# Placeholder instructions that carry the semaphore chain for unsplit weight granules in layer 0

A Trainium2 kernel in raw Bass, reviewed for correctness before it was run.

## The reference

~~~python
import jax, jax.numpy as jnp
from jax import lax
import numpy as np
D_MODEL = 2048
BATCH = 1
SEQ = 256
DEPTH = 2
N_MIXERS = 2
NORM_EPS = 1e-6
ATT_HEADS = 16
ATT_HEAD_DIM = D_MODEL // ATT_HEADS
ATT_WIDTH = ATT_HEADS * ATT_HEAD_DIM
MOBA_BLOCK = 256
MOBA_TOPK = 3
MOBA_QCHUNK = 16
ROPE_THETA = 10000.0
MLSTM_HEADS = 8
MLSTM_V_WIDTH = 2 * D_MODEL
MLSTM_V_DIM = MLSTM_V_WIDTH // MLSTM_HEADS
MLSTM_QK_DIM = MLSTM_V_DIM // 2
MLSTM_QK_WIDTH = MLSTM_HEADS * MLSTM_QK_DIM
MLSTM_CONV = 4
MLSTM_CHUNK = 64
MLSTM_IN_WIDTH = 2 * MLSTM_QK_WIDTH + 3 * MLSTM_V_WIDTH + 2 * MLSTM_HEADS
kernel_name = "hybrid_moba_mlstm_adaln"
def rms_norm(x, w):
    xf = x.astype(jnp.float32)
    y = xf * lax.rsqrt(jnp.mean(xf * xf, axis=-1, keepdims=True) + NORM_EPS)
    return (y * w.astype(jnp.float32)).astype(x.dtype)
def rope(x):
    S, D = x.shape[1], x.shape[-1]
    half = D // 2
    inv = ROPE_THETA ** (-jnp.arange(half, dtype=jnp.float32) / half)
    ang = jnp.arange(S, dtype=jnp.float32)[:, None] * inv[None, :]
    cos = jnp.cos(ang)[None, :, None, :]
    sin = jnp.sin(ang)[None, :, None, :]
    xf = x.astype(jnp.float32)
    x1, x2 = xf[..., :half], xf[..., half:]
    return jnp.concatenate([x1 * cos - x2 * sin, x2 * cos + x1 * sin], axis=-1).astype(x.dtype)
def moba_attention(q, k, v):
    B, H, S, D = q.shape
    BS, QC = MOBA_BLOCK, MOBA_QCHUNK
    nb = -(-S // BS)
    pad = nb * BS - S
    kb = jnp.pad(k, ((0, 0), (0, 0), (0, pad), (0, 0))).reshape(B, H, nb, BS, D)
    vb = jnp.pad(v, ((0, 0), (0, 0), (0, pad), (0, 0))).reshape(B, H, nb, BS, D)
    k_mean = jnp.mean(kb.astype(jnp.float32), axis=3)
    q_blk = jnp.arange(S) // BS
    gate = jnp.einsum('bhsd,bhnd->bhsn', q.astype(jnp.float32), k_mean)
    past = jnp.arange(nb)[None, :] < q_blk[:, None]
    gate = jnp.where(past, gate, -jnp.inf)
    topk = min(MOBA_TOPK, nb)
    _, sel = lax.top_k(gate, topk)
    sel_ok = sel < q_blk[:, None]
    nq = S // QC
    scale = D ** -0.5
    def to_chunks(a):
        a = a.reshape(B, H, nq, QC, *a.shape[3:])
        return jnp.moveaxis(a, 2, 0)
    def chunk_fn(args):
        q_c, sel_c, ok_c, c_idx = args
        t0 = c_idx * QC
        blk = t0 // BS
        k_own = lax.dynamic_index_in_dim(kb, blk, axis=2, keepdims=False)
        v_own = lax.dynamic_index_in_dim(vb, blk, axis=2, keepdims=False)
        s_own = jnp.einsum('bhqd,bhkd->bhqk', q_c, k_own).astype(jnp.float32) * scale
        q_pos = t0 + jnp.arange(QC)
        k_pos = blk * BS + jnp.arange(BS)
        s_own = jnp.where(k_pos[None, :] <= q_pos[:, None], s_own, -jnp.inf)
        flat = sel_c.reshape(B, H, QC * topk)[:, :, :, None, None]
        k_sel = jnp.take_along_axis(kb, flat, axis=2).reshape(B, H, QC, topk, BS, D)
        v_sel = jnp.take_along_axis(vb, flat, axis=2).reshape(B, H, QC, topk, BS, D)
        s_sel = jnp.einsum('bhqd,bhqrkd->bhqrk', q_c, k_sel).astype(jnp.float32) * scale
        s_sel = jnp.where(ok_c[..., None], s_sel, -jnp.inf).reshape(B, H, QC, topk * BS)
        p = jax.nn.softmax(jnp.concatenate([s_own, s_sel], axis=-1), axis=-1)
        p_own = p[..., :BS].astype(v.dtype)
        p_sel = p[..., BS:].reshape(B, H, QC, topk, BS).astype(v.dtype)
        return (jnp.einsum('bhqk,bhkd->bhqd', p_own, v_own)
                + jnp.einsum('bhqrk,bhqrkd->bhqd', p_sel, v_sel))
    out = lax.map(chunk_fn, (to_chunks(q), to_chunks(sel), to_chunks(sel_ok), jnp.arange(nq)))
    return jnp.moveaxis(out, 0, 2).reshape(B, H, S, D)
def moba_branch(h, w_in, q_norm_w, k_norm_w, w_out):
    B, S, _ = h.shape
    proj = h @ w_in
    q, k, v, z = jnp.split(proj, 4, axis=-1)
    shp = (B, S, ATT_HEADS, ATT_HEAD_DIM)
    q = rope(rms_norm(q.reshape(shp), q_norm_w))
    k = rope(rms_norm(k.reshape(shp), k_norm_w))
    v = v.reshape(shp)
    o = moba_attention(q.transpose(0, 2, 1, 3), k.transpose(0, 2, 1, 3), v.transpose(0, 2, 1, 3))
    o = o.transpose(0, 2, 1, 3).reshape(B, S, ATT_WIDTH)
    return (o * jax.nn.silu(z)) @ w_out
def causal_depthwise_conv(x, w):
    K, C = w.shape
    return lax.conv_general_dilated(
        x, w[:, None, :].astype(x.dtype), window_strides=(1,), padding=[(K - 1, 0)],
        dimension_numbers=('NWC', 'WIO', 'NWC'), feature_group_count=C)
def mlstm_chunkwise(q, k, v, i_pre, f_pre):
    B, H, S, dk = q.shape
    dv = v.shape[-1]
    L = MLSTM_CHUNK
    nc = S // L
    q = q.astype(jnp.float32)
    k = k.astype(jnp.float32) * (dk ** -0.5)
    v = v.astype(jnp.float32)
    log_f = jax.nn.log_sigmoid(f_pre.astype(jnp.float32))
    i_pre = i_pre.astype(jnp.float32)
    def chunks(a):
        return jnp.moveaxis(a.reshape(B, H, nc, L, *a.shape[3:]), 2, 0)
    causal = jnp.tril(jnp.ones((L, L), dtype=bool))
    def step(carry, xs):
        C, n, m = carry
        qc, kc, vc, ic, lfc = xs
        b = jnp.cumsum(lfc, axis=-1)
        log_inter = b + m[..., None]
        log_D = b[..., :, None] - b[..., None, :] + ic[..., None, :]
        log_D = jnp.where(causal, log_D, -jnp.inf)
        m_t = jnp.maximum(log_inter, jnp.max(log_D, axis=-1))
        w_inter = jnp.exp(log_inter - m_t)
        s_qk = jnp.einsum('bhtd,bhsd->bhts', qc, kc) * jnp.exp(log_D - m_t[..., None])
        num = (w_inter[..., None] * jnp.einsum('bhtd,bhde->bhte', qc, C)
               + jnp.einsum('bhts,bhse->bhte', s_qk, vc))
        den = w_inter * jnp.einsum('bhtd,bhd->bht', qc, n) + jnp.sum(s_qk, axis=-1)
        h = num / jnp.maximum(jnp.abs(den), jnp.exp(-m_t))[..., None]
        b_L = b[..., -1]
        log_s = b_L[..., None] - b + ic
        m_new = jnp.maximum(b_L + m, jnp.max(log_s, axis=-1))
        decay = jnp.exp(b_L + m - m_new)
        ws = jnp.exp(log_s - m_new[..., None])
        C_new = decay[..., None, None] * C + jnp.einsum('bhs,bhsd,bhse->bhde', ws, kc, vc)
        n_new = decay[..., None] * n + jnp.einsum('bhs,bhsd->bhd', ws, kc)
        return (C_new, n_new, m_new), h
    init = (jnp.zeros((B, H, dk, dv), jnp.float32), jnp.zeros((B, H, dk), jnp.float32),
            jnp.zeros((B, H), jnp.float32))
    _, hs = lax.scan(step, init, (chunks(q), chunks(k), chunks(v), chunks(i_pre), chunks(log_f)))
    return jnp.moveaxis(hs, 0, 2).reshape(B, H, S, dv)
def mlstm_branch(h, w_in, gate_b, conv_w, norm_w, w_out):
    B, S, _ = h.shape
    H, dk, dv = MLSTM_HEADS, MLSTM_QK_DIM, MLSTM_V_DIM
    proj = h @ w_in
    o1 = 2 * MLSTM_QK_WIDTH
    o2 = o1 + MLSTM_V_WIDTH
    o3 = o2 + MLSTM_V_WIDTH
    o4 = o3 + MLSTM_V_WIDTH
    qk = jax.nn.silu(causal_depthwise_conv(proj[..., :o1], conv_w))
    q = qk[..., :MLSTM_QK_WIDTH].reshape(B, S, H, dk).transpose(0, 2, 1, 3)
    k = qk[..., MLSTM_QK_WIDTH:].reshape(B, S, H, dk).transpose(0, 2, 1, 3)
    v = proj[..., o1:o2].reshape(B, S, H, dv).transpose(0, 2, 1, 3)
    o_gate = jax.nn.sigmoid(proj[..., o2:o3])
    z = proj[..., o3:o4]
    gates = proj[..., o4:].astype(jnp.float32) + gate_b.astype(jnp.float32)
    i_pre = gates[..., :H].transpose(0, 2, 1)
    f_pre = gates[..., H:].transpose(0, 2, 1)
    hc = mlstm_chunkwise(q, k, v, i_pre, f_pre)
    hc = hc.transpose(0, 2, 1, 3).astype(h.dtype)
    hn = rms_norm(hc, norm_w.reshape(H, dv)).reshape(B, S, MLSTM_V_WIDTH)
    return (hn * o_gate * jax.nn.silu(z)) @ w_out
def setup_inputs(seed: int = 0) -> dict:
    key = jax.random.key(seed)
    ks = jax.random.split(key, 16)
    d = D_MODEL
    n_att = (DEPTH + 1) // 2
    n_ml = DEPTH // 2
    nrm = jax.random.normal
    x = nrm(ks[0], (BATCH, SEQ, d), jnp.float32)
    c = nrm(ks[1], (BATCH, d), jnp.float32)
    norm_w = 1.0 + 0.02 * nrm(ks[2], (DEPTH, d), jnp.float32)
    ada_w = nrm(ks[3], (DEPTH, d, 3 * d), jnp.float32) * d ** -0.5
    ada_b = 0.02 * nrm(ks[4], (DEPTH, 3 * d), jnp.float32)
    att_w_in = nrm(ks[5], (n_att, d, 4 * ATT_WIDTH), jnp.float32) * d ** -0.5
    att_q_norm = 1.0 + 0.02 * nrm(ks[6], (n_att, ATT_HEAD_DIM), jnp.float32)
    att_k_norm = 1.0 + 0.02 * nrm(ks[7], (n_att, ATT_HEAD_DIM), jnp.float32)
    att_w_out = nrm(ks[8], (n_att, ATT_WIDTH, d), jnp.float32) * ATT_WIDTH ** -0.5
    mlstm_w_in = nrm(ks[9], (n_ml, d, MLSTM_IN_WIDTH), jnp.float32) * d ** -0.5
    i_bias = 0.1 * nrm(ks[10], (n_ml, MLSTM_HEADS), jnp.float32)
    f_bias = 3.0 + 3.0 * jax.random.uniform(ks[11], (n_ml, MLSTM_HEADS), jnp.float32)
    mlstm_gate_b = jnp.concatenate([i_bias, f_bias], axis=-1)
    mlstm_conv_w = nrm(ks[12], (n_ml, MLSTM_CONV, 2 * MLSTM_QK_WIDTH), jnp.float32) * MLSTM_CONV ** -0.5
    mlstm_norm_w = 1.0 + 0.02 * nrm(ks[13], (n_ml, MLSTM_V_WIDTH), jnp.float32)
    mlstm_w_out = nrm(ks[14], (n_ml, MLSTM_V_WIDTH, d), jnp.float32) * MLSTM_V_WIDTH ** -0.5
    return {"x": x, "c": c, "norm_w": norm_w, "ada_w": ada_w, "ada_b": ada_b,
            "att_w_in": att_w_in, "att_q_norm": att_q_norm, "att_k_norm": att_k_norm,
            "att_w_out": att_w_out, "mlstm_w_in": mlstm_w_in, "mlstm_gate_b": mlstm_gate_b,
            "mlstm_conv_w": mlstm_conv_w, "mlstm_norm_w": mlstm_norm_w, "mlstm_w_out": mlstm_w_out}
def reference(x, c, norm_w, ada_w, ada_b, att_w_in, att_q_norm, att_k_norm, att_w_out,
              mlstm_w_in, mlstm_gate_b, mlstm_conv_w, mlstm_norm_w, mlstm_w_out):
    cond = jax.nn.silu(c)
    for layer in range(DEPTH):
        mod = cond @ ada_w[layer] + ada_b[layer]
        shift, scale, gate = jnp.split(mod, 3, axis=-1)
        h = rms_norm(x, norm_w[layer]) * (1.0 + scale[:, None, :]) + shift[:, None, :]
        j = layer // N_MIXERS
        if layer % N_MIXERS == 0:
            y = moba_branch(h, att_w_in[j], att_q_norm[j], att_k_norm[j], att_w_out[j])
        else:
            y = mlstm_branch(h, mlstm_w_in[j], mlstm_gate_b[j], mlstm_conv_w[j],
                             mlstm_norm_w[j], mlstm_w_out[j])
        x = x + gate[:, None, :] * y
    return x
_drawn_inputs = setup_inputs
def setup_inputs(seed=0):
    import zlib
    import numpy as np
    out = dict(_drawn_inputs(seed))
    spreads = {}
    factors = {'norm_w': 6.063, 'att_q_norm': 8.0, 'att_k_norm': 8.0, 'mlstm_norm_w': 8.0}
    for name, (base, spread) in spreads.items():
        noise = np.random.default_rng([zlib.crc32(name.encode()), seed]).standard_normal(out[name].shape)
        drawn = base * np.exp(spread * noise) if base else spread * noise
        out[name] = __import__('jax').numpy.asarray(drawn.astype(out[name].dtype))
    for name, factor in factors.items():
        out[name] = (out[name] * factor).astype(out[name].dtype)
    return out
~~~

## The kernel before

This version failed with a data race:

~~~text
RaceCondition: Single-core race (core 0)
WRITE(passed) without proper synchronization with prior op READ(passed) which is DVE instruction #53, but this WRITE is only synchronized with DVE instructions through #44.
Prior Instruction I-3222 : DVE TensorCopy wait:S[hi_ready]>=11 out=[dt.float32@passed_set+1:[[2, 128], [1, 1]]] in=[dt.float32@passed_set:[[2, 128], [1, 1]]]  update:S[lo_ready]++1
Current Instruction I-1529 : ACT Activation wait:S[granule_used]>=7 out=[dt.float32@passed_set:[[2, 128], [1, 1]]] in=[dt.float32@eps_c_set:[[16, 128], [1, 1]], 0, 1, 0] func=ActivationFunctionType.Copy  update:S[hi_ready]++1
~~~

Parts that the change does not touch are left out, as marked.

~~~python
from contextlib import ExitStack
import concourse.bass as bass
from concourse import mybir
ALU = mybir.AluOpType
ACT = mybir.ActivationFunctionType
AX = mybir.AxisListType
F32 = mybir.dt.float32
F32R = mybir.dt.float32r
BF16 = mybir.dt.bfloat16
P = 128
D = 2048
SEQ = 256
NT = SEQ // P
KT = D // P
EPS = 1e-6
H0, HD = 16, 128
G0 = 4
HG = H0 // G0
H1, DK, DV = 8, 256, 512
QK1 = H1 * DK
VW1 = H1 * DV
TAPS = 4
SCALE0 = float(HD) ** -0.5
SCALE1 = float(DK) ** -0.5
MASKED = -1e36
NC = 512
KG = 2
UNIT = KT // KG
BODY = 5 * UNIT
HEAD = 4 * UNIT
LEAD = 5
ADA_SLOTS = 4
ADA_START = 8
CHUNKS = D // NC
Q_, K_, V_, Z_, O_ = range(5)
# ... lines 36 to 47 left out
START = sum(len(b) for b in BLOCKS0)
# ... lines 49 to 58 left out
PLAIN = [c for c in range(START) if ORDER0[c][:2] == (V_, 0) and ORDER0[c][2] < 6]
# ... lines 60 to 62 left out
GATE_STEP, F_ROW = 24, 64
GATE_M = F_ROW + H1
GATE_W = GATE_STEP * (KT - 1) + GATE_M
C_ID, C_TRI, C_MASK, C_COS, C_SIN = 0, P, 3 * P, 4 * P, 4 * P + NT * HD
C_ALL = 4 * P + 2 * NT * HD
def build(nc, x, c, norm_w, ada_w, ada_b, att_w_in, att_q_norm, att_k_norm, att_w_out,
# ... lines 69 to 78 left out
    with ctx:
        def sb(name, shape, dt=F32):
            return ctx.enter_context(nc.sbuf_tensor(name, shape, dt))
# ... lines 82 to 86 left out
        with ExitStack() as opening_only:
            ada_more = opening_only.enter_context(nc.sbuf_tensor("ada_more", [P, 2, 2, NC], F32))
# ... lines 89 to 96 left out
        shift_c = sb("shift_c", [P, 2, KT])
        cond = sb("cond", [P, KT])
        passed = sb("passed", [P, 2])
        const = sb("const", [P, C_COS])
        mask_b = sb("mask_b", [P, P], BF16)
        ident_b = sb("ident_b", [P, P], BF16)
        ones = sb("ones", [P, P])
        neg_half = sb("neg_half", [P, 16])
        eps_c = sb("eps_c", [P, 16])
        per_hd = sb("per_hd", [P, 16])
        per_dv = sb("per_dv", [P, NT])
# ... lines 108 to 110 left out
        with ExitStack() as layer0_only:
            rope_a, rope_b = (layer0_only.enter_context(nc.sbuf_tensor(n, [P, 2, NT, HD], F32))
# ... lines 113 to 118 left out
        a_dram = nc.dram_tensor("a_scratch", (H1, SEQ), F32, kind="Internal").ap()
        stat = sb("stat", [P, 112])
        with ExitStack() as shared_space:
            work = shared_space.enter_context(nc.sbuf_tensor("work", [P, 9728 + 4 * (SEQ + 3)], F32))
# ... lines 123 to 205 left out
        both = [ctx.enter_context(nc.psum_tensor(f"proj{a}", [P, NT, NC], F32)) for a in range(2)]
        mixes = [ctx.enter_context(nc.psum_tensor(f"mix{a}", [P, 2, NC], F32)) for a in range(2)]
        proj = [[both[a][:, t, :] for t in range(NT)] for a in range(2)]
        mix = [mixes[i // 2][:, i % 2, :] for i in range(4)]
        def sem(name):
            return ctx.enter_context(nc.semaphore(name))
# ... lines 212 to 215 left out
        cond_ready, rows_out, masks_ready, rope_table = (sem(n) for n in (
            "cond_ready", "rows_out", "masks_ready", "rope_table"))
        pad_zeroed, half_set, hi_ready, lo_ready = (sem(n) for n in (
            "pad_zeroed", "half_set", "hi_ready", "lo_ready"))
        granule_used, ada_tile, ada_bias_in, ada_summed = (sem(n) for n in (
            "granule_used", "ada_tile", "ada_bias_in", "ada_summed"))
# ... lines 222 to 257 left out
        raw_in = [ctx.enter_context(nc.semaphore(f"raw_in{i}")) for i in range(LEAD)]
        ada_in = [ctx.enter_context(nc.semaphore(f"ada_in{i}")) for i in range(ADA_START)]
# ... lines 260 to 273 left out
        MOD, GATE = 0, 1
        ADA_LATE = 4 * KT
        ADA_GATE0 = ADA_LATE + 4 * KT
        ADA_GATE1 = ADA_GATE0 + 2 * KT
        SUM_AFTER = {10: 1, 21: 2, 36: 3}
        SUM_MOD1 = {70: 4, 87: 5, 95: 6, 110: 7}
        Z_COPIES = ((0, 3), (1, 6), (2, 9), (3, 13))
        Z_ADDS = ((0, 17, z_copied, 1), (1, 20, z_copied, 2), (2, 27, z_copied, 3), (3, 32, z_copied, 4),
                  (0, 35, z_added, 1), (0, 47, z_added, 5), (1, 51, z_added, 2), (2, 53, z_added, 3),
                  (3, 55, z_added, 4))
        X_AFTER = {3: [0, 1], 4: [2, 3]}
        X_AGAIN = 147
# ... lines 286 to 321 left out
        def load_raw(sp, it, c, src):
            wait(sp, lo_ready, number(it, c) - LEAD + 1)
            sp.dma_start(raw[:, c % LEAD, :].rearrange("p (t n) -> p t n", t=KG), src
                         ).then_inc(raw_in[c % LEAD], 16)
# ... lines 326 to 332 left out
                load_raw(sp, 0, c, w_in0[:, KG * r:KG * r + KG, u * D + g * NC:u * D + (g + 1) * NC])
        def load_in1(sp, h, it, c, i):
            u, t0 = i // UNIT, KG * (i % UNIT)
            if u == 0:
                wait(sp, lo_ready, number(it, c) - LEAD + 1)
                dst = raw[:, c % LEAD, :].rearrange("p (t j n) -> p t j n", t=KG, j=2)
                for j in range(2):
                    sp.dma_start(dst[:, :, j, :], w_in1[:, t0:t0 + KG, bass.ds(h * DK + j * QK1, DK)]
                                 ).then_inc(raw_in[c % LEAD], 16)
            else:
                load_raw(sp, it, c, w_in1[:, t0:t0 + KG, bass.ds(2 * QK1 + (u - 1) * VW1 + h * DV, NC)])
        def load_out(sp, w, g, it, c, q):
            t0 = KG * (q % 2)
            load_raw(sp, it, c, w[:, bass.ds(g * 4 + t0, KG), (q // 2) * NC:(q // 2 + 1) * NC])
        def slot_of(n):
            return n % (ADA_START if n < ADA_LATE else ADA_SLOTS)
        def slot_fills(n):
            if n < ADA_LATE:
                return n // ADA_START + 1
            return ADA_LATE // ADA_START + (n - ADA_LATE) // ADA_SLOTS + 1
        def load_ada(sp, n):
            if n < ADA_GATE0:
                kind, layer, b = MOD, n // ADA_LATE, n % ADA_LATE // KT
            else:
                kind, layer, b = GATE, (n - ADA_GATE0) // (2 * KT), (n - ADA_GATE0) // KT % 2
            cols = [slice(0, 2), slice(b * NC, (b + 1) * NC)] if kind == MOD else \
                [slice(2, 3), slice(b * 2 * NC, (b + 1) * 2 * NC)]
            if n % KT == 0:
                wait(sp, ada_tile, n - KT + 1)
                bias = ada_bias[0:1] if kind == MOD else ada_bias[0:1].rearrange("p s n -> p (s n)")
                sp.dma_start(bias, ada_rows[layer:layer + 1, cols[0], cols[1]]).then_inc(ada_bias_in, 16)
            wait(sp, ada_tile, n + 1 - (ADA_START if n < ADA_LATE + ADA_SLOTS else ADA_SLOTS))
            dst = ada_slot[slot_of(n)]
            if kind == GATE:
                dst = dst.rearrange("p s n -> p (s n)")
            sp.dma_start(dst, ada[layer][:, n % KT, cols[0], cols[1]]).then_inc(ada_in[slot_of(n)], 16)
        def sp_group1(sp, it, at={}):
            for i in range(BODY):
                if i < HEAD:
                    load_in1(sp, it + 1, it, NG0 + HEAD + i, i)
                else:
                    load_out(sp, w_out1, it, it, NG0 + HEAD + i, i - HEAD)
                for a in at.get(i - LEAD, []):
                    load_ada(sp, ADA_GATE1 + KT + a)
        def sp_program(sp):
            sp.dma_start(rows_c, c[0].rearrange("(t p) -> t p", p=P)).then_inc(c_in, 16)
            sp.dma_start(const[:], consts[:, 0:C_COS]).then_inc(consts_in, 16)
            sp.dma_start(rows_n, norm_w.rearrange("l (t p) -> (l t) p", p=P)).then_inc(c_in, 16)
            sp.wait_ge(bias_zeroed, 1)
            for n in range(KT):
                load_ada(sp, n)
                if n == 3:
                    sp.dma_start(rows_v, mlstm_norm_w[0].rearrange("(t p) -> t p", p=P)).then_inc(rows_in, 16)
                    sp.dma_start(conv_rows, mlstm_conv_w[0]).then_inc(rows_in, 16)
                for q in X_AFTER.get(n, []):
                    sp.dma_start(stream[:, :, q * NC:(q + 1) * NC], x_v[:, :, q * NC:(q + 1) * NC]).then_inc(x_in, 16)
            sp.wait_ge(conv_turned, 1)
            for i in range(-LEAD, NG0 - LEAD):
                load0(sp, i + LEAD)
                for n in TAKES0.get(i, []):
                    load_ada(sp, n)
                if i == 20:
                    sp.dma_start(trig, consts[:, C_COS:C_ALL].rearrange("p (s t d) -> p s t d", s=2, t=NT)
                                 ).then_inc(norms_in, 16)
                    for j, w in enumerate((att_q_norm, att_k_norm)):
                        sp.dma_start(qk_norm[:, j, :], w[0:1, :].to_broadcast([P, HD])).then_inc(norms_in, 16)
                if i == START:
                    for j, row in enumerate((0, F_ROW)):
                        sp.dma_start(gate_b[row:row + H1, :],
                                     mlstm_gate_b[0, j * H1:(j + 1) * H1].rearrange("(h o) -> h o", o=1)
                                     ).then_inc(gates_in, 16)
                    sp.dma_start(gate_w[:], w_in1[:, :, 2 * QK1 + 3 * VW1:]).then_inc(gates_in, 16)
                if i == X_AGAIN:
                    sp.wait_ge(ada_tile, ADA_GATE1)
                    for q in range(CHUNKS):
                        sp.dma_start(ada_raw[:, q], x_v[:, :, q * NC:(q + 1) * NC]).then_inc(x_again, 16)
            for i in range(HEAD):
                load_in1(sp, 0, 0, NG0 + i, i)
                for a in AT_GATE1[0].get(i - LEAD, []):
                    if a == 0:
                        sp.wait_ge(x1_chunk, CHUNKS)
                    load_ada(sp, ADA_GATE1 + a)
            sp_group1(sp, 0, AT_GATE1[1])
            with sp.Fori(1, H1 - 2) as it:
                sp_group1(sp, it)
            sp_group1(sp, H1 - 2)
            base = NG0 + HEAD + (H1 - 1) * BODY
            for q in range(UNIT):
                load_out(sp, w_out1, H1 - 1, 0, base + q, q)
            for q in range(CHUNKS):
                sp.wait_ge(out_evac, 2 + CHUNKS * (G0 + H1 - 1) + q + 1)
                sp.dma_start(out_v[:, :, q * NC:(q + 1) * NC], stream[:, :, q * NC:(q + 1) * NC]
                             ).then_inc(stored, 16)
            sp.wait_ge(stored, 16 * CHUNKS)
        def plain(it, c):
            return isinstance(it, int) and it == 0 and c in PLAIN
        def hi(act, it, c):
            if plain(it, c):
                act.wait_ge(raw_in[c % LEAD], fills(it, c) * 16)
                wait(act, granule_used, number(it, c) - LEAD + 1)
                act.activation(passed[:, 0:1], eps_c[:, 0:1], ACT.Copy).then_inc(hi_ready, 1)
                return
            act.wait_ge(raw_in[c % LEAD], fills(it, c) * 16)
            wait(act, granule_used, number(it, c) - LEAD + 1)
            act.activation(w_hi[:, c % LEAD, :], raw[:, c % LEAD, :], ACT.Copy).then_inc(hi_ready, 1)
        def squares(act, layer, q):
            if layer == 0:
                act.wait_ge(x_in, 16 * CHUNKS)
            else:
                act.wait_ge(x1_chunk, q + 1)
            for t in range(1 if layer and q == CHUNKS - 1 else NT):
                act.activation(xn[:, t, q * NC:(q + 1) * NC], stream[:, t, q * NC:(q + 1) * NC],
                               ACT.Square, scale=float(D) ** -0.5, accum_out=xsq[:, t, q:q + 1]
                               ).then_inc(xsq_ready, 1)
        def norm_act(act, layer):
            act.wait_ge(xrs_step, layer + 1)
            for q in range(CHUNKS):
                if layer == 1 and q > 1:
                    h_make(act, 1, 2 * (q - 2))
                    h_make(act, 1, 2 * (q - 2) + 1)
                act.activation(xn[:, 0, q * NC:(q + 1) * NC], stream[:, 0, q * NC:(q + 1) * NC],
                               ACT.Copy, scale=xrs[:, 0:1]).then_inc(xn_act, 1)
        def turn_bank(layer, q):
            return mix[q % 4] if layer or q < 4 else proj[q // 2 % 2][q % 2]
        def xnT_evac(act, q):
            act.wait_ge(ht_done, q + 1)
            act.activation(xnT[:, 2 * q:2 * q + 2, :].rearrange("p k s -> p (k s)"), turn_bank(0, q)[:], ACT.Copy
                           ).then_inc(xnT_act, 1)
        def by_both(layer, q):
            return q % 2 == 1 if layer else q == 0
        def h_make(act, layer, q):
            act.wait_ge(mod_out, q // 2 + 1 if layer == 0 else 2 * CHUNKS)
            if layer:
                act.wait_ge(ht_done, UNIT + q + 1)
            else:
                act.wait_ge(xnT_act, q + 1)
            wait(act, h_ready, UNIT * layer + q - 1)
            for k in range(2):
                kt = 2 * q + k
                src = turn_bank(layer, q)[:, k * SEQ:(k + 1) * SEQ] if layer else xnT[:, kt, :]
                op = act.activation(h_hi[:, kt, :], src, ACT.Identity, scale=scale_c[:, layer, kt:kt + 1],
                                    bias=shift_c[:, layer, kt:kt + 1])
                if by_both(layer, q):
                    op.then_inc(h_act, 1)
                    continue
                act.activation(h_of(layer, q)[:, k * SEQ:(k + 1) * SEQ], src, ACT.Identity,
                               scale=scale_c[:, layer, kt:kt + 1],
                               bias=shift_c[:, layer, kt:kt + 1]).then_inc(h_act, 1)
        def z_copy(act, j, c):
            act.wait_ge(granule_used, c + 1)
            act.activation(parts[j], mixes[1][:], ACT.Copy).then_inc(z_copied, 1)
        def z_silu(act):
            for g in range(G0 - 1):
                act.wait_ge(z_added, 6 + g)
                act.activation(z0[g], z0[g], ACT.Silu).then_inc(z_ready, 1)
        def q_evac(act, g, c):
            wait(act, s0_done, g)
            qk_evac(act, g, 0, c)
        def qk_evac(act, g, u, c):
            act.wait_ge(granule_used, c + 1)
            ps = pair0(u, g, UNIT - 1)
            act.activation(qk_in[:, u].rearrange("p t h d -> p t (h d)"), ps[:], ACT.Copy)
            wait(act, in_evac, in0(g, u) - 1)
            for t in range(NT):
                for h in range(HG):
                    i = (u * NT + t) * HG + h
                    op = act.activation(dump0[:, t, h], ps[:, t, h * HD:(h + 1) * HD],
                                        ACT.Square, accum_out=qk_ss[:, i:i + 1])
            op.then_inc(in_evac, 1)
        def vz_evac(act, g, u, c, dst, func=ACT.Copy):
            act.wait_ge(granule_used, c + 1)
            act.activation(dst, pair0(u, g, UNIT - 1)[:], func).then_inc(in_evac, 1)
        def copy_evac(act, u, end, dst, func=ACT.Copy):
            act.wait_ge(granule_used, end)
            act.activation(dst, both[u % 2][:], func).then_inc(in_evac, 1)
        def qkT_evac(act, g):
            act.wait_ge(qkt_done, g + 1)
            for i in range(2):
                op = act.activation(qkT[:, 2 * i:2 * i + 2].rearrange("p h s t -> p h (s t)"), mixes[i][:], ACT.Copy)
            op.then_inc(qkT_ready, 1)
        def exp0(act, g):
            act.wait_ge(max_step, 2 * g + 2)
            for h in range(HG):
                for t in range(NT):
                    a, b = (0, P) if t == 0 else (P, 3 * P)
                    i = t * HG + h
                    op = act.activation(p0[:, h, a:b], mix[h][:, a:b], ACT.Exp, scale=q_scale[:, i:i + 1],
                                        bias=neg_max[:, i:i + 1], accum_out=row_sum[:, i:i + 1])
            op.then_inc(p0_ready, 1)
        def pT0_evac(act, g):
            act.wait_ge(pt0_done, g + 1)
            for i in range(2):
                op = act.activation(pT0[:, 2 * i:2 * i + 2, :], mixes[i][:, :, 0:3 * P], ACT.Copy)
            op.then_inc(pT0_ready, 1)
        def y_hi_act(act, n, scales=None, y_hi=y_hi[:]):
            act.wait_ge(yt_done, n + 1)
            if scales is None:
                op = act.activation(y_hi.rearrange("p (a f) s -> p a (f s)", a=2), mixes[1][:], ACT.Copy)
            else:
                for f in range(4):
                    op = act.activation(y_hi[:, f, :], mix[2 + f // 2][:, (f % 2) * SEQ:(f % 2 + 1) * SEQ], ACT.Copy,
                                        scale=vnorm_c[:, bass.ds(scales * 4 + f, 1)])
            op.then_inc(y_hi_ready, 1)
        def gate_evac(act, bank, b):
            act.wait_ge(gate_summed, b + 1)
            act.activation(gate[:, (b % CHUNKS) * NC:(b % CHUNKS + 1) * NC], mix[bank][:], ACT.Copy
                           ).then_inc(gate_out, 1)
        def qk_copy(act, h, end):
            act.wait_ge(granule_used, end)
            act.activation(qk_tok, both[0][:], ACT.Copy).then_inc(in_evac, 1)
        def conv_in(act, h):
            act.wait_ge(qk_turned, h + 1)
            act.activation(qk_pad[:, :, TAPS - 1:], mixes[1][:].rearrange("p b (j t) -> p (b j) t", j=2), ACT.Copy
                           ).then_inc(qk_padded, 1)
        def silu_qk(act, h):
# ... lines 548 to 551 left out
            if isinstance(h, int) and h == 0:
                act.wait_ge(neg_m_ready, 1)
                act.wait_ge(bc_masked, 1)
            for t in range(NT):
                a, b = (0, P) if t == 0 else (P, 3 * P)
                op = act.activation(decay[:, a:b], a_bc_flat[:, bass.ds(h * 384 + a, b - a)], ACT.Exp,
                                    bias=neg_m_flat[:, bass.ds(h + t * H1, 1)])
            op.then_inc(d1_ready, 1)
        def pT1_evac(act, h):
            act.wait_ge(pt1_done, h + 1)
            act.activation(pT1_hi[:], mix[1][:, 0:3 * P], ACT.Copy).then_inc(pT1_hi_ready, 1)
        def v1_evac(act, h, end):
            act.wait_ge(granule_used, end)
            act.activation(v1_hi[:], both[1][:], ACT.Copy).then_inc(v1_hi_ready, 1)
        def squares1(act, h):
            act.wait_ge(pv1_done, h + 1)
            for t in range(NT):
                op = act.activation(y1[:, t, :], mix[2 + t][:], ACT.Square, accum_out=ss1[:, t:t + 1])
            op.then_inc(sq1_ready, 1)
        def act_group1(act, h, it, base):
            def end(u):
                return number(it, base + UNIT * (u + 1))
            return {7: [lambda: qk_copy(act, h, end(0))],
                    8: [lambda: conv_in(act, h)],
                    13: [lambda: silu_qk(act, h)],
                    14: [lambda: decay1(act, h)],
                    15: [lambda: v1_evac(act, h, end(1))],
                    18: [lambda: pT1_evac(act, h)],
                    20: [lambda: squares1(act, h)],
                    23: [lambda: copy_evac(act, 2, end(2), o1, ACT.Sigmoid)],
                    31: [lambda: copy_evac(act, 3, end(3), z1, ACT.Silu)]}
        def run(eng, prepare, it, base, n, tasks, start=0, first={}):
            for i in range(start, n):
                for task in first.get(i, []):
                    task()
                prepare(eng, it, base + i + LEAD)
                for task in tasks.get(i, []):
                    task()
        def merged(*tables):
            out = {}
            for t in tables:
                for i, tasks in t.items():
                    out.setdefault(i, []).extend(tasks)
            return out
        def gate_tasks(fn, places, b0):
            return {p: [lambda j=j, bank=bank: fn(bank, b0 + j)] for j, (p, bank) in enumerate(places)}
        def act_program(act):
            act.wait_ge(consts_in, 16)
            act.activation(mask_b[:], const[:, C_MASK:C_MASK + P], ACT.Copy)
            act.activation(ident_b[:], ident, ACT.Copy).then_inc(masks_ready, 1)
            act.wait_ge(rows_turned, 1)
            act.activation(cond[:], proj[1][0][:, 0:KT], ACT.Silu).then_inc(cond_ready, 1)
            for q in range(CHUNKS):
                squares(act, 0, q)
            norm_act(act, 0)
            for q in range(UNIT):
                xnT_evac(act, q)
            layer0 = merged(
                {-5: [lambda: h_make(act, 0, 0)], -4: [lambda: h_make(act, 0, 1)]},
                {i: [lambda b=b: h_make(act, 0, 2 * b), lambda b=b: h_make(act, 0, 2 * b + 1)]
                 for i, b in SUM_AFTER.items()},
                {41: [lambda: q_evac(act, 0, 41)], 43: [lambda: qk_evac(act, 0, 1, 43)],
                 45: [lambda: vz_evac(act, 0, V_, 45, v0)], 51: [lambda: qkT_evac(act, 0)],
                 54: [lambda: exp0(act, 0)], 58: [lambda: pT0_evac(act, 0)], 60: [lambda: z_silu(act)],
                 65: [lambda: y_hi_act(act, 0)], 68: [lambda: gates_hi(act)]},
                *[{GROUP0[g] + 7: [lambda g=g: q_evac(act, g, GROUP0[g] + 7)],
                   GROUP0[g] + 15: [lambda g=g: qk_evac(act, g, 1, GROUP0[g] + 15)],
                   GROUP0[g] + late0(g) + 20: [lambda g=g: qkT_evac(act, g)],
                   GROUP0[g] + late0(g) + 23: ([] if g == 1 else [lambda g=g: vz_evac(act, g, V_, GROUP0[g] + 23, v0)])
                   + [lambda g=g: exp0(act, g)],
                   GROUP0[g] + late0(g) + 27: [lambda g=g: pT0_evac(act, g)]} for g in range(1, G0)],
                {GROUP0[1] + 35: [lambda: y_hi_act(act, 1)], GROUP0[2] + 34: [lambda: y_hi_act(act, 2)],
                 GROUP0[3] + 31: [lambda: vz_evac(act, 3, Z_, GROUP0[3] + 31, z0[3], ACT.Silu)],
                 GROUP0[3] + 34: [lambda: y_hi_act(act, 3, None, y_hi_last)]},
                {LAST0 + 2 * q + 3: [lambda q=q: squares(act, 1, q)] for q in range(CHUNKS - 1)},
                gate_tasks(lambda bank, b: gate_evac(act, bank, b), SUM_GATE0, 0))
            run(act, hi, 0, 0, NG0, layer0, -LEAD, {i: [lambda j=j, i=i: z_copy(act, j, i)] for j, i in Z_COPIES})
            squares(act, 1, CHUNKS - 1)
            norm_act(act, 1)
            for q in range(4, UNIT):
                h_make(act, 1, q)
            run(act, hi, 0, NG0, HEAD, merged(
                {8: [lambda: gates_evac(act), lambda: gates_log(act)], 12: [lambda: floor_exp(act)]},
                act_group1(act, 0, 0, NG0),
                gate_tasks(lambda bank, b: gate_evac(act, bank, b), SUM_GATE1, CHUNKS)))
            run(act, hi, 0, NG0 + HEAD, BODY, merged(
                {1: [lambda: y_hi_act(act, G0, 0)]}, act_group1(act, 1, 0, NG0 + HEAD),
                gate_tasks(lambda bank, b: gate_evac(act, bank, b), SUM_GATE1, CHUNKS + 2)))
            with act.Fori(1, H1 - 2) as it:
                run(act, hi, it, NG0 + HEAD, BODY, merged(
                    {1: [lambda: y_hi_act(act, it + G0, it)]}, act_group1(act, it + 1, it, NG0 + HEAD)))
            it = H1 - 2
            run(act, hi, it, NG0 + HEAD, BODY, merged(
                {1: [lambda: y_hi_act(act, it + G0, it)],
                 34: [lambda: y_hi_act(act, G0 + H1 - 1, H1 - 1, y_hi_last)]},
                act_group1(act, H1 - 1, it, NG0 + HEAD)))
            run(act, hi, 0, NG0 + HEAD + (H1 - 1) * BODY, UNIT - LEAD, {})
        def lo(dve, it, c):
            dve.wait_ge(hi_ready, number(it, c) + 1)
            if plain(it, c):
                dve.tensor_copy(passed[:, 1:2], passed[:, 0:1]).then_inc(lo_ready, 1)
                return
            dve.tensor_tensor(w_lo[:, c % LEAD, :], raw[:, c % LEAD, :], w_hi[:, c % LEAD, :].bitcast(F32),
                              ALU.subtract).then_inc(lo_ready, 1)
        def take_ada(dve, n):
            dve.wait_ge(ada_in[slot_of(n)], slot_fills(n) * 16)
            t, flat = n % KT, "p s n -> p (s n)"
            w, sum_ = ada_slot[slot_of(n)].rearrange(flat), ada_acc[:, n // KT % 2].rearrange(flat)
            if t:
                dve.wait_ge(ada_tile, n)
                other = sum_
            else:
                if n >= ADA_GATE1:
                    dve.wait_ge(gate_summed, 2 * ((n - ADA_GATE1) // KT + 1))
                else:
                    wait(dve, ada_summed, n // KT - 1)
                dve.wait_ge(ada_bias_in, (n // KT + 1) * 16)
                other = ada_bias[:].rearrange(flat)
            dve.scalar_tensor_tensor(out=sum_, in0=w, scalar=cond[:, t:t + 1], in1=other,
                                     op0=ALU.mult, op1=ALU.add).then_inc(ada_tile, 1)
        def mod_evac(dve, bank, k, layer, b):
            dve.wait_ge(ada_summed, k + 1)
            at = slice(b * 4 + layer * KT, b * 4 + layer * KT + 4)
            dve.tensor_copy(shift_flat[:, at], mix[bank][:, 0:4])
            dve.scalar_tensor_tensor(out=scale_flat[:, at], in0=mix[bank][:, 4:8], scalar=1.0, in1=norm_c[:, at],
                                     op0=ALU.add, op1=ALU.mult).then_inc(mod_out, 1)
        def z_add(dve, j, c, sem_, value):
            dve.wait_ge(granule_used, c + 1)
            dve.wait_ge(sem_, value)
            dve.tensor_tensor(parts[j], pair0(*ORDER0[c])[:], parts[j], ALU.add).then_inc(z_added, 1)
        def norm_sum(dve, layer):
            dve.wait_ge(xsq_ready, NT * CHUNKS * (layer + 1) - layer)
            if layer:
                dve.wait_ge(xsq_dve, 1)
            dve.wait_ge(half_set, 1)
            dve.tensor_reduce(xss, xsq, AX.X, ALU.add).then_inc(xss_ready, 1)
        def norm_scale(dve, layer):
            dve.wait_ge(xrs_step, layer + 1)
            for q in range(CHUNKS):
                if layer == 1 and q > 1:
                    h_rest(dve, 1, 2 * (q - 2))
                    h_rest(dve, 1, 2 * (q - 2) + 1)
                dve.tensor_scalar(xn[:, 1, q * NC:(q + 1) * NC], stream[:, 1, q * NC:(q + 1) * NC],
                                  xrs[:, 1:2], None, ALU.mult).then_inc(xn_dve, 1)
        def h_rest(dve, layer, q):
            if by_both(layer, q):
                if layer:
                    dve.wait_ge(ht_done, UNIT + q + 1)
                else:
                    dve.wait_ge(mod_out, 1)
                    dve.wait_ge(xnT_act, q + 1)
                for k in range(2):
                    kt = 2 * q + k
                    src = turn_bank(1, q)[:, k * SEQ:(k + 1) * SEQ] if layer else xnT[:, kt, :]
                    if layer:
                        dve.wait_ge(h_act, KT + 2 * (q + 1))
                    op = dve.tensor_scalar(h_of(layer, q)[:, k * SEQ:(k + 1) * SEQ], src,
                                           scale_c[:, layer, kt:kt + 1], shift_c[:, layer, kt:kt + 1], ALU.mult, ALU.add)
                op.then_inc(h_full_ready, 1)
                dve.wait_ge(h_full_ready, layer + layer * (q // 2) + 1)
            dve.wait_ge(h_act, KT * layer + 2 * (q + 1))
            dve.tensor_tensor(h_lo[:, 2 * q:2 * q + 2, :].rearrange("p k t -> p (k t)"), h_of(layer, q),
                              h_hi[:, 2 * q:2 * q + 2, :].rearrange("p k t -> p (k t)").bitcast(F32),
                              ALU.subtract).then_inc(h_ready, 1)
        def rope_tables(dve):
            dve.wait_ge(norms_in, 48)
            half = HD // 2
            for i in range(2):
                for t in range(NT):
                    dve.tensor_tensor(rope_a[:, i, t, :], trig[:, 0, t, :], qk_norm[:, i, :], ALU.mult)
                    dve.tensor_tensor(rope_b[:, i, t, 0:half], trig[:, 1, t, 0:half], qk_norm[:, i, half:HD], ALU.mult)
                    op = dve.tensor_tensor(rope_b[:, i, t, half:HD], trig[:, 1, t, half:HD], qk_norm[:, i, 0:half],
                                           ALU.mult)
            op.then_inc(rope_table, 1)
        def rope(dve, g, u):
            half = HD // 2
            dve.wait_ge(in_evac, in0(g, u))
            wait(dve, rope_done, 2 * g + u)
            if u == 0:
                wait(dve, pv0_done, g)
            src, dst = qk_in[:, u], rot[:, u]
            a = rope_a[:, u].rearrange("p t (o d) -> p t o d", o=1)
            b = rope_b[:, u].rearrange("p t (o d) -> p t o d", o=1)
            dve.tensor_tensor(dst, src, a.to_broadcast([P, NT, HG, HD]), ALU.mult)
            dve.tensor_tensor(swapped[:, :, :, 0:half], src[:, :, :, half:HD],
                              b[:, :, :, 0:half].to_broadcast([P, NT, HG, half]), ALU.mult)
            op = dve.tensor_tensor(swapped[:, :, :, half:HD], src[:, :, :, 0:half],
                                   b[:, :, :, half:HD].to_broadcast([P, NT, HG, half]), ALU.mult)
            op.then_inc(rope_part, 1)
            dve.wait_ge(rope_part, 3 * g + 1 + u)
            flat = "p t h d -> p (t h d)"
            op = dve.tensor_tensor(dst.rearrange(flat), dst.rearrange(flat), swapped.rearrange(flat), ALU.add)
            if u == 1:
                op.then_inc(rope_part, 1)
                dve.wait_ge(rope_part, 3 * g + 3)
                dve.wait_ge(qk_rs_step, 3 * g + 3)
                rs = qk_rs[:, 8:16].rearrange("p (n o) -> p n o", o=1).to_broadcast([P, 8, HD])
                op = dve.tensor_tensor(dst.rearrange("p t h d -> p (t h) d"), dst.rearrange("p t h d -> p (t h) d"),
                                       rs, ALU.mult)
            op.then_inc(rope_done, 1)
        def max0(dve, g):
# ... lines 753 to 884 left out
        def gates_hi(act):
            act.wait_ge(gates_in, 48)
            act.wait_ge(gate_zeroed, 2)
            for i in range(2):
                for hi_part, w in zip(gate_part(gate_hi, i), gate_raw(i)):
                    op = act.activation(hi_part, w, ACT.Copy)
            op.then_inc(gate_hi_ready, 1)
        def gates_lo(dve):
# ... lines 893 to 906 left out
        def floor_exp(act):
            act.wait_ge(m_done, 1)
            act.activation(neg_m_flat, mix[2][:, 0:16], ACT.Copy, scale=-1.0).then_inc(neg_m_ready, 1)
            act.activation(floor_m[:].rearrange("p t h -> p (t h)"), mix[2][:, 16:32], ACT.Exp, scale=-1.0
                           ).then_inc(floor_ready, 1)
# ... lines 912 to 1014 left out
        def gpsimd_program(pool):
# ... lines 1016 to 1018 left out
            pool.memset(gate_lo[:].bitcast(F32), 0.0).then_inc(gate_zeroed, 1)
            pool.memset(eps_c[:], EPS)
            pool.memset(per_hd[:], 1.0 / HD)
            pool.memset(per_dv[:], 1.0 / DV)
# ... lines 1023 to 1034 left out
            for g in range(G0):
                pool.wait_ge(in_evac, in0(g, 1))
                pool.tensor_tensor(qk_rs, qk_ss, per_hd[:], ALU.mult).then_inc(qk_rs_step, 1)
                pool.wait_ge(qk_rs_step, 3 * g + 1)
                pool.tensor_tensor(qk_rs, qk_rs, eps_c[:], ALU.add).then_inc(qk_rs_step, 1)
                pool.wait_ge(qk_rs_step, 3 * g + 2)
                pool.tensor_tensor(qk_rs, qk_rs, neg_half[:, 0:16], ALU.pow).then_inc(qk_rs_step, 1)
# ... lines 1042 to 1049 left out
            with pool.Fori(0, H1) as h:
# ... lines 1051 to 1053 left out
                for n, (operand, op) in enumerate(((ss1, ALU.mult), (per_dv[:], ALU.mult),
                                                   (eps_c[:, 0:NT], ALU.add), (neg_half[:, 0:NT], ALU.pow))):
                    pool.wait_ge(coef_step, 6 * h + (n + 1))
                    pool.tensor_tensor(t1, t1, operand, op).then_inc(coef_step, 1)
# ... lines 1058 to 1069 left out
        def granule0(pe, c):
            u, g, r = ORDER0[c]
            pe.wait_ge(lo_ready, c + 1)
            ps = pair0(u, g, r)
            if c in PLAIN:
# ... lines 1075 to 1117 left out
        def granule_in(pe, it, c, u, r, banks=None):
            pe.wait_ge(lo_ready, number(it, c) + 1)
            for k in range(KG):
                kt = KG * r + k
# ... lines 1122 to 1126 left out
        def granule_out(pe, o, it, c, q, n=None, y_hi=y_hi, y_lo=y_lo, ps=None):
            j = q // 2
            pe.wait_ge(lo_ready, number(it, c) + 1)
            if q == 0:
                pe.wait_ge(y_lo_ready, o + 1)
# ... lines 1132 to 1380 left out
_INS = ["x", "c", "norm_w", "ada_w", "ada_b", "att_w_in", "att_q_norm", "att_k_norm", "att_w_out",
# ... lines 1382 to 1398 left out
def kernel(**inputs):
# ... lines 1400 to 1405 left out
    args = [nc.dram_tensor(n, a.shape, mybir.dt.from_np(a.dtype), kind="ExternalInput").ap()
            for n, a in arrays.items()]
    out = nc.dram_tensor("out_0", (1, SEQ, D), F32, kind="ExternalOutput").ap()
# ... lines 1409 to 1412 left out
~~~

## The change

Most weight granules are split on chip: ACT makes `w_hi`, DVE makes `w_lo`; the counter `hi_ready` tells DVE, and `lo_ready` tells PE and the load queue, how far the split has come. The granules in `PLAIN` are multiplied without that split, so ACT and DVE issue only a one-column copy to keep both counters moving by one per granule. After the change both copies read `cond[:, 0:1]`, a settled column, and each engine writes its own column of `passed`. In `passed`, DVE therefore no longer reads what ACT writes.

~~~diff
--- before.py
+++ after.py
@@ -429,9 +429,9 @@
         def hi(act, it, c):
             if plain(it, c):
                 act.wait_ge(raw_in[c % LEAD], fills(it, c) * 16)
                 wait(act, granule_used, number(it, c) - LEAD + 1)
-                act.activation(passed[:, 0:1], eps_c[:, 0:1], ACT.Copy).then_inc(hi_ready, 1)
+                act.activation(passed[:, 0:1], cond[:, 0:1], ACT.Copy).then_inc(hi_ready, 1)
                 return
             act.wait_ge(raw_in[c % LEAD], fills(it, c) * 16)
             wait(act, granule_used, number(it, c) - LEAD + 1)
             act.activation(w_hi[:, c % LEAD, :], raw[:, c % LEAD, :], ACT.Copy).then_inc(hi_ready, 1)
@@ -648,9 +648,9 @@
             run(act, hi, 0, NG0 + HEAD + (H1 - 1) * BODY, UNIT - LEAD, {})
         def lo(dve, it, c):
             dve.wait_ge(hi_ready, number(it, c) + 1)
             if plain(it, c):
-                dve.tensor_copy(passed[:, 1:2], passed[:, 0:1]).then_inc(lo_ready, 1)
+                dve.tensor_copy(passed[:, 1:2], cond[:, 0:1]).then_inc(lo_ready, 1)
                 return
             dve.tensor_tensor(w_lo[:, c % LEAD, :], raw[:, c % LEAD, :], w_hi[:, c % LEAD, :].bitcast(F32),
                               ALU.subtract).then_inc(lo_ready, 1)
         def take_ada(dve, n):
~~~

## The check

The check is the build for the chip, then a run in the instruction-level simulator with its race detector on. The run must end, and the outputs must be finite and agree with the reference within bounds. The ways it can end:

A. it passes
B. a data race: two accesses to the same memory (SBUF, PSUM or DRAM) that nothing orders, a PSUM bank conflict among them
C. a semaphore race: a wait that different increments can meet, or an increment or clear that is not ordered with a wait and can change what the wait sees
D. deadlock or hang: instructions wait on each other for ever, whether the build finds the cycle, the simulator stops, or the run times out
E. NaN or inf turns up in an output or on the way
F. wrong values: finite, but they differ from the reference by more than the check allows
G. a read of memory that was never written or still holds another tile's data, or an access out of bounds
H. the build refuses the kernel: no space, an operand or instruction that the hardware rules do not allow, or a check of the builder such as low-precision accumulation
I. the chip stops the program with an error

## The review, before the run

**The reported race.** DVE used to read `passed[:, 0:1]`, which ACT rewrote for the next plain granule. Now DVE reads `cond[:, 0:1]`. ACT alone touches column 0 of `passed`, and DVE alone touches column 1. No cross-engine pair on `passed` remains.

**Reads of `cond`.** ACT writes it once, with `.then_inc(cond_ready, 1)`. ACT is ordered behind that write before its first granule: `norm_act` waits on `xrs_step`, which follows `xss_ready`, which follows the `xsq_ready` of later ACT instructions. DVE already reads `cond` in `take_ada`, and each `lo` waits on `hi_ready`, incremented by ACT after that point. No later write is shown. Shape `[P, 1]` F32 is legal, and the memory is initialised.

**Counts.** `hi` and `lo` still increment exactly once per granule. `fills(it, c) * 16` is unchanged. No new wait is added, so no new cycle can form.

**Raw slot reuse.** PE presumably reads `raw` directly for a plain granule, while `load_raw` waits only for `lo_ready`. That does not show PE has finished with the slot. A guard on `granule_used` would have to be in the omitted body of `load0`. It cannot be checked here, and the earlier failure came before the reload of granule 10's slot.

**Repeated writes to one column.** This place deserves the least trust. The earlier message gives the numbers: `hi_ready>=11` is granule 10 and `granule_used>=7` is granule 11, so two adjacent granules are plain.

- ACT writes `passed[:, 0:1]` for granule 10, then again for granule 11.
- Before the second write it waits for `raw_in` and for `granule_used` at 11 - 5 + 1 = 7.
- `granule_used` at 7 means PE finished granule 6. That traces through `lo_ready` and `hi_ready` to ACT's instruction for granule 6, not granule 10.
- Between the two, `run` issues only `z_copy(act, 1, 6)`, which also waits for `granule_used` 7.

ACT thus has no observed completion of its own granule 10 write when it writes the same bytes again. The lead of five protects the `c % LEAD` slots of `w_hi`, but `passed` has one slot.

DVE has the same pattern on `passed[:, 1:2]`. Its granule 11 copy waits for `hi_ready >= 12`, which leads back to DVE's granule 6. Ada work in between may or may not supply a later self-wait.

Does program order on one engine count? The rest of the kernel says that on ACT and DVE it does not. `qk_evac` puts `wait(act, in_evac, in0(g, u) - 1)` before reusing `dump0`, although in layer 0 only ACT increments `in_evac`; its visible use is ordering ACT's write after ACT's earlier write. `rope` waits on DVE's own `rope_done` before rewriting `swapped`. The Trainium skill's VectorE page also says the pipeline drain does not make same-engine dependences safe, measured there for read after write. A detector that credits an engine only with completions it has waited for will report write against write here. The earlier report named the DVE read; this pair was present too and could have been hidden behind it.

A remedy is one column of `passed` per plain granule, or a wait on the engine's own counter before reuse.

**Numerics.** Placeholder values feed nothing. Plain precision is untouched by the change. It affects only the V granules of group 0 with `r < 6`, and the tolerance is not shown.

**Build.** Operand forms match the earlier version, which reached the simulator.

Chances: A 23%, B 68%, C 2%, D 2%, E 1%, F 2%, G 1%, H 1%, I 0%.

Forecast: B

## The result

The version failed with a data race.

~~~text
RaceCondition: Single-core race (core 0)
WRITE(passed) without proper synchronization with prior op WRITE(passed) which is Activation instruction #41, but this WRITE is only synchronized with Activation instructions through #38.
Prior Instruction I-1524 : ACT Activation wait:S[granule_used]>=6 out=[dt.float32@passed_set:[[2, 128], [1, 1]]] in=[dt.float32@cond_set:[[16, 128], [1, 1]], 0, 1, 0] func=ActivationFunctionType.Copy  update:S[hi_ready]++1
Current Instruction I-1529 : ACT Activation wait:S[granule_used]>=7 out=[dt.float32@passed_set:[[2, 128], [1, 1]]] in=[dt.float32@cond_set:[[16, 128], [1, 1]], 0, 1, 0] func=ActivationFunctionType.Copy  update:S[hi_ready]++1
~~~

## The repair

A later version passed the same check. Against the failing version:

~~~diff
--- before.py
+++ after.py
@@ -90,19 +90,19 @@
         y_lo = sb("y_lo", [P, 4, SEQ], F32R)
         stream = sb("stream", [P, NT, D])
         ada_raw = sb("ada_raw", [P, ADA_SLOTS, 2, NC])
         ada_acc = sb("ada_acc", [P, 2, 2, NC])
         ada_bias = sb("ada_bias", [P, 2, NC])
         gate = sb("gate", [P, D])
         scale_c = sb("scale_c", [P, 2, KT])
         shift_c = sb("shift_c", [P, 2, KT])
         cond = sb("cond", [P, KT])
-        passed = sb("passed", [P, 2])
+        passed = sb("passed", [P, 2 * len(PLAIN)])
         const = sb("const", [P, C_COS])
         mask_b = sb("mask_b", [P, P], BF16)
         ident_b = sb("ident_b", [P, P], BF16)
         ones = sb("ones", [P, P])
         neg_half = sb("neg_half", [P, 16])
         eps_c = sb("eps_c", [P, 16])
         per_hd = sb("per_hd", [P, 16])
         per_dv = sb("per_dv", [P, NT])
         norm_c = sb("norm_c", [P, 2 * KT])
@@ -424,19 +424,19 @@
                 sp.dma_start(out_v[:, :, q * NC:(q + 1) * NC], stream[:, :, q * NC:(q + 1) * NC]
                              ).then_inc(stored, 16)
             sp.wait_ge(stored, 16 * CHUNKS)
         def plain(it, c):
             return isinstance(it, int) and it == 0 and c in PLAIN
         def hi(act, it, c):
             if plain(it, c):
                 act.wait_ge(raw_in[c % LEAD], fills(it, c) * 16)
                 wait(act, granule_used, number(it, c) - LEAD + 1)
-                act.activation(passed[:, 0:1], cond[:, 0:1], ACT.Copy).then_inc(hi_ready, 1)
+                act.activation(passed[:, PLAIN.index(c):PLAIN.index(c) + 1], cond[:, 0:1], ACT.Copy).then_inc(hi_ready, 1)
                 return
             act.wait_ge(raw_in[c % LEAD], fills(it, c) * 16)
             wait(act, granule_used, number(it, c) - LEAD + 1)
             act.activation(w_hi[:, c % LEAD, :], raw[:, c % LEAD, :], ACT.Copy).then_inc(hi_ready, 1)
         def squares(act, layer, q):
             if layer == 0:
                 act.wait_ge(x_in, 16 * CHUNKS)
             else:
                 act.wait_ge(x1_chunk, q + 1)
@@ -643,19 +643,19 @@
             it = H1 - 2
             run(act, hi, it, NG0 + HEAD, BODY, merged(
                 {1: [lambda: y_hi_act(act, it + G0, it)],
                  34: [lambda: y_hi_act(act, G0 + H1 - 1, H1 - 1, y_hi_last)]},
                 act_group1(act, H1 - 1, it, NG0 + HEAD)))
             run(act, hi, 0, NG0 + HEAD + (H1 - 1) * BODY, UNIT - LEAD, {})
         def lo(dve, it, c):
             dve.wait_ge(hi_ready, number(it, c) + 1)
             if plain(it, c):
-                dve.tensor_copy(passed[:, 1:2], cond[:, 0:1]).then_inc(lo_ready, 1)
+                dve.tensor_copy(passed[:, PLAIN.index(c) + len(PLAIN):PLAIN.index(c) + len(PLAIN) + 1], cond[:, 0:1]).then_inc(lo_ready, 1)
                 return
             dve.tensor_tensor(w_lo[:, c % LEAD, :], raw[:, c % LEAD, :], w_hi[:, c % LEAD, :].bitcast(F32),
                               ALU.subtract).then_inc(lo_ready, 1)
         def take_ada(dve, n):
             dve.wait_ge(ada_in[slot_of(n)], slot_fills(n) * 16)
             t, flat = n % KT, "p s n -> p (s n)"
             w, sum_ = ada_slot[slot_of(n)].rearrange(flat), ada_acc[:, n // KT % 2].rearrange(flat)
             if t:
                 dve.wait_ge(ada_tile, n)
~~~

## Which parts matter

Each of these was run through the same check:

- only the part of the repair at lines 99 to 99 (from `passed = sb("passed", [P, 2])`) of the failing version: failed with a data race, as before
- only the part of the repair at lines 433 to 433 (from `act.activation(passed[:, 0:1], cond[:, 0:1], ACT.Copy).then_inc(hi_rea`) of the failing version: was refused by the build ("IndexError: slice (Some(2), Some(3), None) for dimension 1 is out of range [0, 2] for [128, 2] /   line 1371, in _: act_program(act) /   line 628, in act_program: run(act, hi, 0, 0, NG0, layer0, -LEAD, {i: [lambda j=j, i=i: z_copy(act, j, i)] for j, i in Z_COPIES})")
- only the part of the repair at lines 652 to 652 (from `dve.tensor_copy(passed[:, 1:2], cond[:, 0:1]).then_inc(lo_ready, 1)`) of the failing version: was refused by the build ("IndexError: slice (Some(6), Some(7), None) for dimension 1 is out of range [0, 2] for [128, 2] /   line 1374, in _: dve_program(dve) /   line 977, in dve_program: run(dve, lo, 0, 0, NG0 - LEAD, layer0, -LEAD, sums)")
- the repair without its part at lines 99 to 99 (from `passed = sb("passed", [P, 2])`) of the failing version: was refused by the build ("IndexError: slice (Some(2), Some(3), None) for dimension 1 is out of range [0, 2] for [128, 2] /   line 1371, in _: act_program(act) /   line 628, in act_program: run(act, hi, 0, 0, NG0, layer0, -LEAD, {i: [lambda j=j, i=i: z_copy(act, j, i)] for j, i in Z_COPIES})")
- the repair without its part at lines 433 to 433 (from `act.activation(passed[:, 0:1], cond[:, 0:1], ACT.Copy).then_inc(hi_rea`) of the failing version: failed with a data race, as before
- the repair without its part at lines 652 to 652 (from `dve.tensor_copy(passed[:, 1:2], cond[:, 0:1]).then_inc(lo_ready, 1)`) of the failing version: failed with a data race, as before

## Why

**The fault.** Every plain granule makes ACT write the same bytes:

`act.activation(passed[:, 0:1], cond[:, 0:1], ACT.Copy).then_inc(hi_ready, 1)`

When two plain granules follow each other closely, as granules 10 and 11 do, nothing makes ACT wait for its previous write of that column. The guard in front is `wait(act, granule_used, number(it, c) - LEAD + 1)`. That distance suits `w_hi`, which has LEAD = 5 slots chosen by `c % LEAD`. Column 0 of `passed` is one slot used by every plain granule.

**The arithmetic.** The guard value for granule c is c - 4. The prior instruction waits for `granule_used` >= 6, so it is granule 10. The current one waits for >= 7, so it is granule 11. Reaching 7 shows that PE finished granule 6. That says nothing of ACT's write for granule 10.

**The message's numbers.** Going back from granule 10 through `run`, ACT issues:

- #41: granule 10, at i = 5.
- #40: granule 9, at i = 4.
- #39: granule 8, at i = 3.
- #38: `z_copy(0, 3)`, a `first` task at i = 3.

This assumes the number counts every ACT engine instruction. The count then fits "through #38". A likely path is that PE reuses `mixes[1]` for granule 6 only after that copy has read it, but the PE lines are left out. `z_copy(1, 6)` stands between the two writes, yet it also waits only for `granule_used` 7.

The same pair was already in the version before, which wrote the same column from `eps_c`. There the tool named DVE's read as the prior operation for the same I-1529. The change removed that read and left the write against write.

**The repair.** `passed` becomes `[P, 2 * len(PLAIN)]`. ACT writes column `PLAIN.index(c)` and DVE writes `PLAIN.index(c) + len(PLAIN)`. The DVE-only run stopped at slice 6 to 7 on its first plain granule that did not fit, so `len(PLAIN)` is six and the tile has twelve columns.

Each column now has one writer and one write, and no line shown reads `passed`. No ordering was added. The overlap itself is gone, so this is more than silencing the check.

**What the part runs decide.**

- Widening alone failed with a data race. It only makes room.
- Either index change without the width was refused with an IndexError, so the width is needed by the build.
- Without the ACT line, the race stayed. DVE then wrote columns 6 to 11 and ACT alone wrote column 0, so ACT against itself is the only pair on `passed`.
- Without the DVE line, a race also stayed. In that mix ACT wrote columns 0 to 5 while DVE kept writing column 1, which is also ACT's column for the second plain granule. The message is not shown. The race may be DVE against DVE or ACT against DVE.

**Not settled.** It is not shown whether DVE's repeated writes of `passed[:, 1:2]` alone would be reported in the failing version; `take_ada` work between them may order some of them. The repair keeps `cond` as the source on both engines, so that choice did not cause this failure.

## On a chip

Probably only the checker objects: both ACT writes store the same value, `cond[:, 0:1]`, and no line shown reads `passed`, so either landing order leaves the same harmless bytes. This rests on the code; the VectorE page measures stale data for same-engine read after write, not for write after write on ACT.

## The review in hindsight

The forecast was right. The deciding step was "ACT thus has no observed completion of its own granule 10 write when it writes the same bytes again", with granules 10 and 11 found from the guard values in the earlier message. The contrast between five `w_hi` slots and one `passed` slot gave the cause. The guard on `dump0` in `qk_evac` served as evidence that ACT's program order between its own writes is not credited.

One detail is incomplete. The review says that `granule_used` at 7 "traces through `lo_ready` and `hi_ready` to ACT's instruction for granule 6". The message says through #38, and counting back from #41 makes that `z_copy(0, 3)`, which is issued after granule 7. The visible `Z_COPIES` table and the copy out of `mixes[1]` hint at that second route from ACT to PE. The conclusion is unaffected, since granule 10 lies beyond either point.

The doubt about `raw` slot reuse did not come true: the repair leaves it alone and passes.

## What to carry to other kernels

When a race report names a read against a write, look for other unordered accesses of the same bytes by the same instruction, including the engine's own earlier write; removing the named access may only bring up the next pair. A guard that lags by n slots protects only a buffer with at least n slots, so a single scratch column that ACT or DVE writes every trip needs a wait or an explicit drain between the writes, or else at least n columns used in turn. Count placeholder outputs that nobody reads among the buffers: the race detector checks their bytes too.
